# A change to a kernel

A Trainium2 kernel in raw Bass. Each change is traced through the code before it is run; then its result is given, and at the end why.

## The inputs

From the reference program:

~~~python
D_MODEL = 1024
BATCH = 1
SEQ = 512
DEPTH = 1
D_RNN = D_MODEL
RNN_BLOCKS = 16
RNN_BLOCK_W = D_RNN // RNN_BLOCKS
CONV_W = 4
LRU_C = 8.0
HEAD_DIM = 64
N_Q_HEADS = D_MODEL // HEAD_DIM
N_KV_HEADS = 4
GQA_GROUP = N_Q_HEADS // N_KV_HEADS
WINDOW = 128
ATTN_BLOCK = WINDOW
ROPE_THETA = 10000.0
Q_W = N_Q_HEADS * HEAD_DIM
KV_W = N_KV_HEADS * HEAD_DIM
D_FF = 4 * D_MODEL
PLE_DIM = 256
NORM_EPS = 1e-6
IN_WIDTHS = [D_RNN, D_RNN, Q_W, KV_W, KV_W, D_MODEL, D_MODEL]
IN_TOTAL = int(sum(IN_WIDTHS))
SPLIT_IDX = [int(v) for v in np.cumsum(IN_WIDTHS)[:-1]]
DEPTH_2 = 2
ROPE_THETA_2 = 500000.0
MAX_POS_OFFSET = 4096
A_HEAD_DIM = 64
A_HEADS = D_MODEL // (2 * A_HEAD_DIM)
A_ROT = A_HEAD_DIM // 4
A_PATTERNS = ((128, 1), (512, 4), (2048, 16))
B_HEADS = D_MODEL // 128
B_Q_LORA = 3 * D_MODEL // 8
B_KV_LORA = D_MODEL // 4
B_NOPE = 64
B_ROPE = 32
B_V = 64
C_HEAD_DIM = 64
C_HEADS = D_MODEL // (2 * C_HEAD_DIM)
C_ROT = C_HEAD_DIM // 4
CONV_WIDTH = 3
Q_BLOCK = 128
def setup_inputs(seed=0):
    out = dict(first_inputs(seed))
    for name, value in second_inputs(seed + 1).items():
        if name != "x":
            out[name + "_2"] = value
    return out
def setup_inputs(seed=0):
    import zlib
    import numpy as np
    out = dict(_drawn_inputs(seed))
    spreads = {}
    factors = {'g_mix': 8.0,
     'conv_b': 3.671,
     'b_rg': 8.0,
     'b_ig': 8.0,
     'q_gain': 8.0,
     'k_gain': 8.0,
     'sinks': 25.058,
     'g_mlp': 3.841,
     'g_ple': 64.0,
     'ab_q_norm_2': 44.296,
     'ab_w_q_up_2': 4.503,
     'ab_kv_norm_2': 64.0,
     'c_subln_2': 26.367,
     'ffn_conv_b_2': 8.0}
    for name, (base, spread) in spreads.items():
        noise = np.random.default_rng([zlib.crc32(name.encode()), seed]).standard_normal(out[name].shape)
        drawn = base * np.exp(spread * noise) if base else spread * noise
        out[name] = __import__('jax').numpy.asarray(drawn.astype(out[name].dtype))
    for name, factor in factors.items():
        out[name] = (out[name] * factor).astype(out[name].dtype)
    return out
~~~

## The kernel

This version passes the check below. Parts that the changes do not touch are left out, as marked.

~~~python
import math
from collections import deque
from contextlib import ExitStack
from itertools import chain
import numpy as np
import concourse.bass as bass
from concourse import mybir
ALU = mybir.AluOpType
ACT = mybir.ActivationFunctionType
AX = mybir.AxisListType
F32 = mybir.dt.float32
F32R = mybir.dt.float32r
I32 = mybir.dt.int32
P = 128
S = 512
D = 1024
KT = D // P
# ... lines 18 to 27 left out
C_HEADS = 8
ALPHA = 4 ** 0.25
RMS_EPS, LN_EPS = 1e-6, 1e-5
LRU_C = 8.0
LAMBDA_INIT = 0.8 - 0.6 * math.exp(-0.3)
MASKED = -float(2 ** 99)
# ... lines 34 to 37 left out
VEC_COLS = [("g_mix", KT), ("conv_w", 4 * KT), ("conv_b", KT), ("b_rg", KT), ("b_ig", KT), ("lam", KT),
# ... lines 39 to 42 left out
VEC_AT, N_VEC = {}, 0
for _name, _n in VEC_COLS:
    VEC_AT[_name] = N_VEC
    N_VEC += _n
MATS = ["ident", "ones", "ones_head", "swap_half", "swap_rot"]
class Engine:
    def __init__(self, engine, sem):
        self.engine, self.sem, self.count, self.waited, self.last = engine, sem, 0, {}, None
    def wait(self, *tokens):
        for t in tokens:
# ... lines 53 to 57 left out
            sem, value = t
            key = sem.name
            if self.waited.get(key, 0) < value:
                self.waited[key] = value
                self.engine.wait_ge(sem, value)
    def push(self, fn, after=()):
        self.wait(*after)
        self.last = fn(self.engine)
    def mark(self):
        self.count += 1
        self.last.then_inc(self.sem, 1)
        return (self.sem, self.count)
    def step(self, fn, after=()):
        self.push(fn, after)
        return self.mark()
class Loads:
    def __init__(self, sem):
        self.sem, self.count = sem, 0
    def load(self, eng, out, in_, after=()):
        self.count += 16
        eng.push(lambda e: e.dma_start(out, in_), after)
        eng.last.then_inc(self.sem, 16)
        return (self.sem, self.count)
class Buf:
    def __init__(self, ap):
        self.ap, self.ready, self.free, self.open, self.used = ap, [], [], False, 0
class Pair:
    def __init__(self, hi, lo):
        self.hi, self.lo, self.ready, self.free = hi, lo, [], []
def f32(ap):
    return ap.bitcast(F32)
def program(nc, ctx, dram, n_chunks):
    sb = lambda name, shape, dt=F32: ctx.enter_context(nc.sbuf_tensor(name, shape, dt))
    sem = lambda name: ctx.enter_context(nc.semaphore(name))
    pe, act = Engine(nc.tensor, sem("pe_done")), Engine(nc.scalar, sem("act_done"))
    dve, pool = Engine(nc.vector, sem("dve_done")), Engine(nc.gpsimd, sem("pool_done"))
# ... lines 94 to 109 left out
    vec = sb("vec", [P, N_VEC])
    mats = sb("mats", [P, len(MATS), P])
    ident_r = sb("ident_r", [P, P], F32R)
    small = sb("small", [P, 128])
    psum = [ctx.enter_context(nc.psum_tensor(f"bank{i}", [P, S], F32)) for i in range(8)]
    ACC = 2
# ... lines 116 to 124 left out
    cos_t, sin_t, rstd = Buf(cos_sb[:, :]), Buf(sin_sb[:, :]), Buf(rstd_sb[:, :])
    inv_cols = [Buf(inv_sb[:, i, :]) for i in range(4)]
    ident, ones, ones_head, swap_half, swap_rot = (mats[:, i, :] for i in range(len(MATS)))
    def col(name, i=0):
        return vec[:, VEC_AT[name] + i:VEC_AT[name] + i + 1]
    ld = {}
    def load(name, out, in_, after=(), queue=sp):
        if name not in ld:
            ld[name] = Loads(sem("load_" + name))
        return ld[name].load(queue, out, in_, after)
# ... lines 135 to 138 left out
    raw_slot = [Loads(sem(f"load_w{i}")) for i in range(RAW_SLOTS)]
# ... lines 140 to 157 left out
        free = [slot_used[s], chunk_loaded[c]]
# ... lines 159 to 190 left out
        s, at = slot_of[c], slice(j * P, (j + 1) * P)
# ... lines 192 to 197 left out
    def later(tiles, steps):
        put_off.append([tiles, steps])
    def flush():
        while put_off:
            put_off.pop(0)[1]()
    def products(jobs, operand, kts=None):
# ... lines 204 to 207 left out
        for i, kt in enumerate(kts):
            for name, nt, b in jobs:
                hi, lo, ends = weight(name, kt, nt)
# ... lines 211 to 219 left out
                if last:
                    done = (pe.sem, pe.count) if ends is not None else pe.mark()
# ... lines 222 to 237 left out
    def outputs(jobs, operand, use, kts=None, together=4):
        group = [(name, nt, acc(0, 6)) for name, nt in jobs[:together]]
        if group:
            run(products(group, operand, kts))
        for i, (_, _, b) in enumerate(group):
            use(i, b, b.ready[0])
        for i, (name, nt) in enumerate(jobs[together:], together):
            b = acc(0, 6)
            use(i, b, run(linear(name, nt, operand, b, kts)))
    def run(steps):
        while True:
            try:
                next(steps)
            except StopIteration as end:
                return end.value
    def weave(*streams):
        left = [[0, n, g, *(at or [0.0])] for g, n, *at in streams if g is not None]
        while left:
            s = min(left, key=lambda v: v[3] + (1 - v[3]) * (v[0] + 0.5) / v[1])
            s[0] += 1
            if next(s[2], "end") == "end":
                left.remove(s)
    ring_at, use_count = {}, [0]
    def ring(name, things):
        ring_at[name] = ring_at.get(name, -1) + 1
        return things[ring_at[name] % len(things)]
    def acc(first, last):
        b = min((b for b in bank[first:last] if not b.open), key=lambda b: b.used)
        use_count[0] += 1
        b.used = use_count[0]
        return b
    wait_vec = [got_vec]
    def split(src, ready, dst, lo_engine, hi_engine=None, rows=slice(0, P)):
        hi_engine = hi_engine or act
        free = list(dst.free)
        if hi_engine is act:
            r = act.step(lambda e: e.activation(dst.hi[rows], src[rows], ACT.Copy), [ready, free])
        else:
            r = dve.step(lambda e: e.tensor_copy(dst.hi[rows], src[rows]), [ready, free])
        q = lo_engine.step(lambda e: e.tensor_tensor(dst.lo[rows], src[rows], f32(dst.hi[rows]), ALU.subtract),
                           [ready, free, r])
# ... lines 279 to 284 stand in the diff
    small_ready = [pool.step(lambda e: e.memset(small[:, 0:1], RMS_EPS)),
                   pool.step(lambda e: e.memset(small[:, 1:2], LN_EPS))]
    class Moments:
        def __init__(self, parts):
            self.parts, self.k = parts, 0
        def add(self, src, ready):
            i = self.k % len(self.parts)
            eng, acc = (dve, pool)[i], self.parts[i]
            if self.k < len(self.parts):
                if eng is dve:
                    done = dve.step(lambda e: e.tensor_copy(acc.ap, src), [ready, acc.ready, acc.free])
                else:
                    done = act.step(lambda e: e.activation(acc.ap, src, ACT.Copy), [ready, acc.ready, acc.free])
            else:
                done = eng.step(lambda e: e.tensor_tensor(acc.ap, acc.ap, src, ALU.add), [ready, acc.ready])
# ... lines 300 to 302 left out
        def add_square(self, src, ready, tmp):
            i = self.k % len(self.parts)
            if self.k < len(self.parts):
                acc = self.parts[i]
                sq = act.step(lambda e: e.activation(acc.ap, src, ACT.Square), [ready, acc.ready, acc.free])
# ... lines 308 to 310 left out
            sq = act.step(lambda e: e.activation(tmp.ap, src, ACT.Square), [ready, tmp.ready, tmp.free])
            tmp.ready = [sq]
            tmp.free = [self.add(tmp.ap, [sq])]
# ... lines 314 to 324 left out
        def inverse_root(self, b, scale, eps, per_head=False, factor=None):
# ... lines 326 to 336 left out
    def root_of_columns(b, n, done, spread, scale, eps, factor=None):
        inv = ring("inv", inv_cols)
        iv = inv.ap[:, 0:4 * n]
        b.open = True
        w = act.step(lambda e: e.activation(iv, b.ap[:, 0:4 * n], ACT.Sqrt, bias=eps_col(eps), scale=scale), [done, inv.free, small_ready])
        w = dve.step(lambda e: e.reciprocal(iv, iv), [w])
        if factor is not None:
# ... lines 344 to 346 left out
        inv.free, spread.ready = [w], [w]
# ... lines 348 to 354 left out
    def rstd_from(mom, b, out, scale, eps, factor=None):
        transpose = mom.inverse_root(b, scale, eps, factor=factor)
        def end():
            transpose()
            w = act.step(lambda e: e.activation(out.ap, b.ap, ACT.Copy), [b.ready, out.ready, out.free])
            b.free, out.ready, out.free = [w], [w], []
        return end
    def rms_norm(gain, dst):
        mom = Moments([t[4], t[5]])
        def tile(k):
            tmp = ring("norm_t", t[0:2])
            g = dve.step(lambda e: e.tensor_scalar(tmp.ap, x[k].ap, col(gain, k), None, ALU.mult),
                         [x[k].ready, tmp.ready, tmp.free, wait_vec])
            x[k].free.append(g)
            tmp.ready, tmp.free = [g], split(tmp.ap, g, dst[k], dve if k % 2 else pool)
        def square(k):
            x[k].free.append(mom.add_square(x[k].ap, x[k].ready, ring("norm_s", t[2:4])))
        def finish():
            later(3, rstd_from(mom, bank[7], rstd, 1.0 / D, RMS_EPS))
        return tile, square, finish
    def add_to_x(n, b, done, x_scale=1.0):
        add = dve.step(lambda e: e.scalar_tensor_tensor(x[n].ap, x[n].ap, x_scale, b.ap, ALU.mult, ALU.add),
                       [x[n].ready, x[n].free, done])
        b.free = [add]
# ... lines 379 to 384 stand in the diff
        bank[7].free = [mean]
        for _ in range(FILLER_1):
            next(filler, None)
        sums = bank[6]
        for k in range(KT):
            eng = pool if k % 3 == 1 else dve
            c = eng.step(lambda e, k=k: e.tensor_tensor(x[k].ap, x[k].ap, mu.ap, ALU.subtract),
                         [mean, x[k].ready, x[k].free])
            mu.free.append(c)
            sq = ring("norm_s", t[2:6])
# ... lines 395 to 402 left out
        transpose = root_of_columns(sums, 1, done, sq, 1.0 / D, LN_EPS)
# ... lines 404 to 406 left out
        w = act.step(lambda e: e.activation(rstd.ap, bank[6].ap, ACT.Copy), [bank[6].ready, rstd.ready, rstd.free])
        bank[6].free = [w]
        for k in range(KT):
            eng = pool if k % 3 == 2 else dve
            c = eng.step(lambda e, k=k: e.tensor_tensor(x[k].ap, x[k].ap, rstd.ap, ALU.mult),
                         [w, x[k].ready, x[k].free])
            y = act.step(lambda e, k=k: e.activation(x[k].ap, x[k].ap, ACT.Identity,
                                                     bias=col(b, layer * KT + k), scale=col(g, layer * KT + k)),
                         [c, wait_vec])
            x[k].ready = [y]
            x[k].free = split(x[k].ap, y, dst[k], dve if k % 2 else pool, dve)
        run(filler)
    norm_tile, norm_square, norm_finish = rms_norm("g_mix", a)
    split_ahead(1)
    for k in range(KT):
        norm_tile(k)
        if k == 3:
# ... lines 424 to 449 stand in the diff
            return {"xr": t[p_], "r": t[2 + p_], "gl": t[4 + p_], "xc": t[6 + p_], "i": cos_t, "th": sin_t}
        def convolve(n, b, done):
            xr, xc = roles(n)["xr"], roles(n)["xc"]
            e1 = dve.step(lambda e: e.tensor_tensor(xr.ap, b.ap, rstd.ap, ALU.mult), [done, rstd.ready, xr.ready, xr.free])
            b.free = [e1]
            e2 = act.step(lambda e: e.activation(xc.ap, xr.ap, ACT.Identity, bias=col("conv_b", n),
                                                 scale=col("conv_w", 3 * KT + n)), [e1, xc.ready, xc.free, wait_vec])
            for d in (1, 2, 3):
                e2 = dve.step(lambda e: e.scalar_tensor_tensor(
                    xc.ap[:, d:S], xr.ap[:, 0:S - d], col("conv_w", (3 - d) * KT + n), xc.ap[:, d:S],
                    ALU.mult, ALU.add), [e2])
            xr.ready, xr.free = [e2], []
            xc.ready, xc.free = [e2], split(xc.ap, e2, qk[n % 2], pool)
        def gates(n):
            for name, dst, bias in (("w_rg", roles(n)["r"], "b_rg"), ("w_ig", roles(n)["i"], "b_ig")):
                b = acc(0, 6)
                done = run(linear(name, n, [qk[n % 2]], b))
                g = act.step(lambda e: e.activation(dst.ap, b.ap, ACT.Sigmoid, bias=col(bias, n)),
# ... lines 468 to 470 left out
        def recur(n):
            ro = roles(n)
            av, r, gl, xc, i_, th = ro["xr"], ro["r"], ro["gl"], ro["xc"], ro["i"], ro["th"]
            c_col = c_lru[:, n:n + 1]
            e1 = act.step(lambda e: e.activation(av.ap, r.ap, ACT.Exp, scale=c_col), [r.ready, av.ready, av.free, got_c_lru])
            e2 = act.step(lambda e: e.activation(th.ap, r.ap, ACT.Tanh, scale=c_col), [th.ready, th.free])
            wv = r
            e3 = dve.step(lambda e: e.tensor_tensor(wv.ap, av.ap, av.ap, ALU.mult), [e1, e2])
            e3 = dve.step(lambda e: e.scalar_tensor_tensor(wv.ap, wv.ap, 1.0, th.ap, ALU.add, ALU.mult), [e2, e3])
            e4 = dve.step(lambda e: e.tensor_tensor(i_.ap, i_.ap, xc.ap, ALU.mult), [i_.ready, xc.ready])
            xc.free.append(e4)
            e5 = act.step(lambda e: e.activation(wv.ap, wv.ap, ACT.Sqrt, scale=-1.0), [e3])
            e6 = pool.step(lambda e: e.tensor_tensor(i_.ap, i_.ap, wv.ap, ALU.mult), [e4, e5])
            wv.ready, wv.free = [e6], []
            e7 = dve.step(lambda e: e.tensor_tensor_scan(th.ap, av.ap, i_.ap, 0.0, ALU.mult, ALU.add), [e1, e3, e6])
# ... lines 486 to 491 left out
        for n in range(KT + 1):
# ... lines 493 to 498 left out
            if n < KT:
# ... lines 500 to 502 left out
                e1 = dve.step(lambda e: e.tensor_tensor(gl.ap, b.ap, rstd.ap, ALU.mult), [done, gl.ready, gl.free])
# ... lines 504 to 506 left out
        dst.ready = [load(f"rope{i}", dst.ap, dram["rope1"][i])]
# ... lines 508 to 518 left out
    got_gain = dve.step(lambda e: e.tensor_scalar(q_gain8, col("q_gain"), HD ** -0.5, None, ALU.mult), [wait_vec])
# ... lines 520 to 526 left out
        b.free = [d]
        src.free = [swapped, c]
        cos_t.free, sin_t.free = [c], [d]
        r = dve.step(lambda e: e.tensor_tensor(s1.ap, s1.ap, s0.ap, ALU.add), [c, d])
        s0.ready, s0.free = [r], []
        s1.ready, s1.free = [r], split(s1.ap, r, dst, pool)
    def head_values(src, parts):
        b = acc(0, 2)
        pe.wait(b.free, src.ready, got_mats)
# ... lines 536 to 539 left out
        seen = b.ap.rearrange("p (t d) -> p t d", t=4)
# ... lines 541 to 548 left out
        b.free = prev
# ... lines 550 to 552 left out
        at = stat_at[0]
        stat_at[0] = (at + 4) % 48
        return stats_sb[:, at:at + 4]
    def qkv_first(g):
# ... lines 557 to 560 left out
        for kind, j in [("k", 0)] + [("q", j) for j in range(4)] + [("v", 0)]:
# ... lines 562 to 568 left out
            e1 = dve.step(lambda e: e.tensor_tensor(s.ap, b.ap, rstd.ap, ALU.mult), [done, rstd.ready, s.ready, s.free])
# ... lines 570 to 575 left out
            def norm(mom=mom, s=s, kind=kind, j=j):
# ... lines 577 to 579 left out
                def scale():
# ... lines 581 to 629 left out
    def window_values(g, n, par):
        width, o = (1 if n == 0 else 2), bank[7]
        probs = [t[2 * par], t[2 * par + 1]]
        for cb in range(width):
# ... lines 634 to 648 left out
            product(o.ap, vv[par].hi[:, tt, :], vv[par].lo[:, tt, :], dst.hi, dst.lo,
# ... lines 650 to 653 left out
        if par == 1:
# ... lines 655 to 658 left out
            r = act.step(lambda e: e.activation(hi_out, oview, ACT.Copy), [done, q_free])
# ... lines 660 to 662 left out
        yield
    def window_attention(g):
        units = [(n, par) for n in range(4) for par in range(2)]
        for i in range(len(units) + 1):
# ... lines 667 to 671 left out
            while going:
                going = False
                for s in (soft, vals):
                    if next(s, "end") != "end":
                        going = True
                        yield
    window_out = [[], []]
    WINDOW_STEPS = 16 + 22
    def gate_b_early():
        for n in range(KT):
            b = acc(0, 2)
            done = yield from linear("w_gate_b", n, a, b)
            e1 = dve.step(lambda e: e.tensor_tensor(m[n].ap, b.ap, rstd.ap, ALU.mult), [done, m[n].ready, m[n].free])
            b.free = [e1]
            m[n].ready, m[n].free = [e1], []
            yield
    both_halves = [(0, slice(0, HD)), (1, slice(HD, P))]
    weave((qkv_first(0), 6 * KT))
    flush()
# ... lines 691 to 696 stand in the diff
        h[k].ready = window_out[k // 4]
    def gated_attention(n, b, done):
        e1 = dve.step(lambda e: e.tensor_tensor(m[n].ap, m[n].ap, b.ap, ALU.mult), [done, m[n].ready])
        b.free = [e1]
        m[n].ready, m[n].free = [e1], []
    for k in range(KT):
        m[k].ready = [act.step(lambda e: e.activation(m[k].ap, m[k].ap, ACT.Sigmoid), [m[k].ready])]
# ... lines 704 to 707 left out
    def gate_a(n, b, done):
        e1 = dve.step(lambda e: e.tensor_tensor(t[n].ap, b.ap, rstd.ap, ALU.mult), [done, t[n].ready, t[n].free])
        b.free = [e1]
        e1 = act.step(lambda e: e.activation(t[n].ap, t[n].ap, ACT.Sigmoid), [e1])
        t[n].ready, t[n].free = [e1], []
    def merge(n, b, done):
        e2 = dve.step(lambda e: e.tensor_tensor(t[n].ap, t[n].ap, b.ap, ALU.mult), [done, t[n].ready])
        b.free = [e2]
        e3 = dve.step(lambda e: e.tensor_tensor(m[n].ap, m[n].ap, t[n].ap, ALU.add), [e2, m[n].ready])
# ... lines 717 to 720 left out
    norm_tile, norm_square, norm_finish = rms_norm("g_mlp", h)
# ... lines 722 to 726 left out
    later(3, norm_finish)
    def rotary_tables(freq, sign, ang, n_, pos):
        c1, c2 = 6.28125, float(round((2 * math.pi - 6.28125) * 2 ** 21) / 2 ** 21)
        c3 = 2 * math.pi - c1 - c2
        edge = float(np.nextafter(np.float32(math.pi), np.float32(0)))
        raw_pos = pos.ap.bitcast(I32)
        got = load("pos", raw_pos, dram["positions"], [pos.free, pos.ready])
        w = dve.step(lambda e: e.tensor_copy(ang.ap, raw_pos), [got, ang.free, ang.ready])
        pos.ready, pos.free = [w], []
        w = dve.step(lambda e: e.tensor_scalar(ang.ap, ang.ap, freq, None, ALU.mult), [w, wait_vec])
        w = dve.step(lambda e: e.tensor_scalar(n_.ap, ang.ap, 1.0 / (2 * math.pi), None, ALU.mult), [w, n_.ready, n_.free])
        w = dve.step(lambda e: e.tensor_scalar(n_.ap, n_.ap, 12582912.0, None, ALU.add), [w])
        w = dve.step(lambda e: e.tensor_scalar(n_.ap, n_.ap, -12582912.0, None, ALU.add), [w])
        for c in (c1, c2, c3):
            w = dve.step(lambda e: e.scalar_tensor_tensor(ang.ap, n_.ap, -c, ang.ap, ALU.mult, ALU.add), [w])
        w = dve.step(lambda e: e.tensor_scalar(n_.ap, ang.ap, edge, -edge, ALU.min, ALU.max), [w])
        s = act.step(lambda e: e.activation(sin_t.ap, n_.ap, ACT.Sin), [w, sin_t.ready, sin_t.free])
        w = dve.step(lambda e: e.tensor_scalar(ang.ap, ang.ap, math.pi / 2, None, ALU.add), [w])
        w = dve.step(lambda e: e.tensor_scalar(n_.ap, ang.ap, math.pi, -2 * math.pi, ALU.is_gt, ALU.mult), [w, s])
        w = dve.step(lambda e: e.tensor_tensor(ang.ap, ang.ap, n_.ap, ALU.add), [w])
        n_.ready, n_.free = [w], []
        w = dve.step(lambda e: e.tensor_scalar(ang.ap, ang.ap, edge, -edge, ALU.min, ALU.max), [w])
        c = act.step(lambda e: e.activation(cos_t.ap, ang.ap, ACT.Sin), [w, cos_t.ready, cos_t.free])
        s = dve.step(lambda e: e.tensor_scalar(sin_t.ap, sin_t.ap, sign, None, ALU.mult), [s])
        ang.ready, ang.free = [c], []
        cos_t.ready, sin_t.ready = [c], [s]
        cos_t.free, sin_t.free = [], []
    def load_p(rows):
        for k in range(PLE_KT):
            got = load("p", m[7].ap, rows[k * P:(k + 1) * P, :], [m[7].free, m[7].ready])
            m[7].ready, m[7].free = [got], split(m[7].ap, got, qk[k], pool)
    def squared_relu(j, b, done):
        s = ring("ffn", t[0:4])
        e1 = dve.step(lambda e: e.scalar_tensor_tensor(s.ap, b.ap, 0.0, rstd.ap, ALU.max, ALU.mult),
                      [done, s.ready, s.free, rstd.ready])
        b.free = [e1]
        e2 = act.step(lambda e: e.activation(s.ap, s.ap, ACT.Square), [e1])
        s.ready, s.free = [e2], split(s.ap, e2, a[j], dve)
    load_p(dram["p0"])
    ple_tile, ple_square, ple_finish = rms_norm("g_ple", h)
    N_GRP = D_FF1 // D
    for grp in range(N_GRP):
# ... lines 769 to 775 left out
        if grp == 1:
            rotary_tables(col("freq_ac"), col("sign_ac"), t[5], t[6], t[7])
    def project_p(layer, n_from, n_to):
        for n in range(n_from, n_to):
            c = acc(0, 6)
            done = yield from linear(f"w_ple_proj{layer}", n, qk[0:2], c)
            e = act.step(lambda e: e.activation(m[n].ap, c.ap, ACT.Copy), [done, m[n].ready, m[n].free])
            c.free = [e]
            m[n].ready, m[n].free = [e], []
            yield
    def embed(layer, src, dst, scaled):
        def gate(n, b, done):
            g = ring("ple", t[0:2])
            if scaled:
                e1 = dve.step(lambda e: e.tensor_tensor(g.ap, b.ap, rstd.ap, ALU.mult), [done, g.ready, g.free, rstd.ready])
# ... lines 791 to 797 left out
            e3 = dve.step(lambda e: e.tensor_tensor(x[n].ap, x[n].ap, g.ap, ALU.add), [e2, x[n].ready, x[n].free])
            g.ready, g.free = [e3], []
            x[n].ready, x[n].free = [e3], []
            if dst is not None:
                x[n].free = split(x[n].ap, e3, dst[n], dve if n % 2 else pool)
        outputs([(f"w_ple_gate{layer}", n) for n in range(KT)], src, gate)
    later(3, ple_finish)
# ... lines 805 to 817 stand in the diff
        mask_ready += [r, q]
    def softmax_map(q, k, rows, probs, mask=False, combine=None):
        waiting = None
        for qt in range(4):
            b = ring("scores", bank[ACC:5])
            pe.wait(b.free, q.ready, k.ready)
            cols = slice(qt * P, (qt + 1) * P)
            product(b.ap, q.hi[rows, cols], q.lo[rows, cols], k.hi[rows], k.lo[rows], True, not mask)
            if mask:
                pe.wait(mask_ready)
                pe.push(lambda e: e.matmul(b.ap, ident_r[:, :], mask_hi[:, qt, :], start=False, stop=False))
                pe.push(lambda e: e.matmul(b.ap, ident_r[:, :], mask_lo[:, qt, :], start=False, stop=True))
# ... lines 830 to 834 left out
            p_t = probs[qt] if combine is None else ring("second", m[6:8])
            e2 = act.step(lambda e: e.activation(p_t.ap, b.ap, ACT.Exp, bias=nm, accum_out=z), [e1, p_t.ready, p_t.free])
            b.free = [e2]
            p_t.ready, p_t.free = [e2], []
            def normalise(z=z, p_t=p_t, first=probs[qt], e2=e2):
                e3 = dve.step(lambda e: e.reciprocal(z, z), [e2])
                if combine is None:
                    e4 = dve.step(lambda e: e.tensor_scalar(p_t.ap, p_t.ap, z, None, ALU.mult), [e3])
                    p_t.ready = [e4]
                else:
                    e3 = dve.step(lambda e: e.tensor_tensor(z, z, combine[0], ALU.mult), [e3, combine[1]])
                    e4 = dve.step(lambda e: e.scalar_tensor_tensor(first.ap, p_t.ap, z, first.ap, ALU.mult, ALU.add),
                                  [e3, first.ready])
                    first.ready, p_t.ready = [e4], [e4]
            if waiting is not None:
                waiting()
            waiting = normalise
            if qt < 3:
                yield
        waiting()
        yield
    def times_values(probs, v, o, first, last, room=pt):
        behind, moved = len(room) - 1, []
        for ct in range(4 + behind):
# ... lines 859 to 869 left out
            if ct >= behind:
                c = ct - behind
                src = moved[c]
                if c == 0 and first:
                    pe.wait(*o.free)
                pe.wait(src.ready, v.ready)
# ... lines 876 to 881 left out
        o.free = split(o.ap, o.ready, dst, dve)
    def qkv_of(prefix, n, dst, values, s0, s1):
# ... lines 884 to 887 left out
        for kind in ("q", "k", "v"):
# ... lines 889 to 891 left out
            else:
                b = acc(0, ACC)
                done = yield from linear(prefix + kind, n, a if prefix == "ab_" else h, b)
            s = ring("qkv", m[0:2]) if kind != "v" else values
            e1 = act.step(lambda e: e.activation(s.ap, b.ap, ACT.Copy, scale=HD ** -0.5 if kind == "q" else 1.0),
# ... lines 897 to 899 left out
            if kind != "v":
                later(3, lambda s=s, kind=kind: rotate(s, dst[kind == "k"], swap_rot, s0, s1()))
            yield
    def qkv_mixture(u):
        yield from qkv_of("ab_", u, qk[2 * (u % 2):2 * (u % 2) + 2], m[6 + u % 2], m[2], lambda: ring("rot1", m[3:5]))
    def mixture_softmax(i):
        pair, rows = (i // 2) % 2, slice((i % 2) * HD, (i % 2 + 1) * HD)
        return softmax_map(qk[2 * pair], qk[2 * pair + 1], rows, t[4 * (i % 2):4 * (i % 2) + 4], mask=True)
    def mixture_values(i):
        yield from times_values(t[4 * (i % 2):4 * (i % 2) + 4], vv[i % 2], bank[7], i % 2 == 0, i % 2 == 1)
        if i % 2:
            evacuate(bank[7], h[i // 2])
    def latents():
        for i in range(QL + KVL + 1):
            b = acc(0, ACC)
            done = yield from linear("ab_latent", i, a, b)
            e1 = act.step(lambda e: e.activation(m[i].ap, b.ap, ACT.Copy), [done, m[i].ready, m[i].free])
# ... lines 917 to 920 left out
            yield
    def gain_latent(mom, i, gain, at):
        sq = mom.add_square(m[i].ap, m[i].ready, m[6])
        g = dve.step(lambda e: e.tensor_scalar(m[i].ap, m[i].ap, col(gain, at), None, ALU.mult), [m[i].ready, sq, wait_vec])
        m[i].ready, m[i].free = [g], []
    pt_more = [*pt, Pair(mask_hi[:, 2, :], mask_lo[:, 2, :])]
    def half_of(steps, n):
        for _ in range(n):
            if next(steps, "end") == "end":
# ... lines 930 to 946 stand in the diff
        kv_mom = Moments([rstd_kv])
        for i in range(QL, QL + KVL):
            gain_latent(kv_mom, i, "kv_norm", i - QL)
# ... lines 950 to 955 stand in the diff
                rstd_from(kv_mom, kv_total, rstd_kv, 1.0 / KV_LORA, RMS_EPS)]
        yield
        yield
        for end in ends:
            end()
        yield
    def qkv_latent(hh):
        q_dst, k_dst = qk[2 * (hh % 2)], qk[2 * (hh % 2) + 1]
        b = acc(0, ACC)
        s = m[0]
        done = yield from linear("ab_q_up", hh, a[0:QL], b)
        e1 = dve.step(lambda e: e.tensor_tensor(s.ap, b.ap, rstd.ap, ALU.mult), [done, s.ready, s.free, rstd.ready])
        b.free = [e1]
        s.ready = [e1]
        r = rotate_rows(s, m[1])
        s.ready, s.free = [r], split(s.ap, r, q_dst, pool, rows=slice(0, B_DIM))
        yield
        b2 = acc(0, ACC)
        s2 = m[2 + hh % 2]
        done = yield from linear("ab_kv_up", hh, a[QL:QL + KVL], b2)
        e1 = dve.step(lambda e: e.tensor_tensor(s2.ap, b2.ap, rstd_kv.ap, ALU.mult), [done, s2.ready, s2.free, rstd_kv.ready])
        rstd_kv.free = [e1]
# ... lines 978 to 985 stand in the diff
    def latent_values(i):
        yield from times_values(t[4 * (i % 2):4 * (i % 2) + 4], vv[i % 2], bank[7], i % 2 == 0, i % 2 == 1, pt_more)
        if i % 2:
            evacuate(bank[7], h[4 + i // 2])
# ... lines 990 to 998 stand in the diff
            if slot % 2 == 0:
                main = qkv_mixture(slot // 2)
            part, steps = (half_of(main, PAIR_STEPS // 2) if slot % 2 == 0 else main), PAIR_STEPS // 2
        elif slot == N_A:
            flush()
            rotary_tables(col("freq_b"), col("sign_b"), cos_t, m[6], rstd)
            q_mom = Moments([rstd])
            part, steps = latents(), LATENT_STEPS
# ... lines 1007 to 1024 stand in the diff
            later(2, lambda u=slot // 2 - 1: head_values(m[6 + u % 2], [(1, slice(HD, P))]))
        if slot == N_A:
            head_values(m[7], [(1, slice(HD, P))])
        if N_A < slot <= N_A + B_HEADS:
            j = slot - N_A - 1
            later(1, lambda j=j: head_values(m[2 + j % 2], [(j % 2, slice(HD, P))]))
        if slot == N_A + 1:
            return_slots(EXTRA_A)
            slot_used[EXTRA_A] = pt_more[2].free = [(pe.sem, pe.count)]
    def project_norm(name, layer, src, dst, p_rows, first):
        mom = Moments([t[0], t[1]])
        load_p(p_rows)
        def add(n, b, done):
            add_to_x(n, b, done, ALPHA)
            if n < KT - 1:
                x[n].free = [mom.add(x[n].ap, x[n].ready)]
        for _, n, b in first:
            add(n, b, b.ready[0])
# ... lines 1043 to 1049 stand in the diff
            bias = col("ffn_conv_b", layer * FT2 + ft)
            e1 = act.step(lambda e: e.activation(s.ap, b.ap, ACT.Identity, bias=bias, scale=taps[1]),
                          [done_g, s.ready, s.free, wait_vec])
            e1 = dve.step(lambda e: e.scalar_tensor_tensor(s.ap[:, 1:S], b.ap[:, 0:S - 1], taps[0], s.ap[:, 1:S], ALU.mult, ALU.add), [e1])
            e1 = dve.step(lambda e: e.scalar_tensor_tensor(s.ap[:, 0:S - 1], b.ap[:, 1:S], taps[2], s.ap[:, 0:S - 1], ALU.mult, ALU.add), [e1])
            b.free = [e1]
            e1 = act.step(lambda e: e.activation(s.ap, s.ap, ACT.Gelu_apprx_tanh), [e1])
            c = up()
            e2 = dve.step(lambda e: e.tensor_tensor(s.ap, s.ap, c.ap, ALU.mult), [e1, c.ready])
            c.free = [e2]
            s.ready, s.free = [e2], split(s.ap, e2, hidden[j], dve)
        mom = Moments([t[0], t[1]])
        gate, up = f"ffn_gate{layer}", f"ffn_up{layer}"
        for g0 in range(0, FT2, KT):
            n_j = min(KT, FT2 - g0)
            at = 0
            if g0 == 0:
                jobs = [(name, ft, acc(0, 6)) for name in (gate, up) for ft in range(2)]
                run(products(jobs, src))
                for at in range(2):
                    hidden_tile(at, at, jobs[at][2], jobs[at][2].ready, lambda: jobs[2 + at][2])
                at = 2
            for j in range(at, n_j):
                b, c = acc(0, 6), acc(0, 6)
                done_g = run(linear(gate, g0 + j, src, b))
                def queue_up():
                    run(linear(up, g0 + j, src, c))
                    return c
                hidden_tile(j, g0 + j, b, done_g, queue_up)
            def add_down(n, b, done, first=g0 == 0, last=g0 + n_j == FT2):
                add_to_x(n, b, done, ALPHA if first else 1.0)
# ... lines 1081 to 1092 stand in the diff
    pt_more[2].free = list(slot_used[EXTRA_B])
    lam_raw = m[6].ap[:, 0:4 * HD]
    got = load("lambda", lam_raw, dram["c_lambda"], [m[6].ready, m[6].free])
    lv = lam_raw.rearrange("p (a b d) -> p a b d", a=2, b=2)
    lam_prod = m[7].ap[:, 0:2 * HD].rearrange("p (a d) -> p a d", a=2)
    lam2, neg_lam = small[:, 3:5], small[:, 5:6]
    w = dve.step(lambda e: e.tensor_tensor(lam_prod, lv[:, :, 0, :], lv[:, :, 1, :], ALU.mult), [got, m[7].ready, m[7].free])
    w = dve.step(lambda e: e.tensor_reduce(lam2, lam_prod, AX.X, ALU.add), [w])
    m[6].ready, m[7].ready = [w], [w]
    w = act.step(lambda e: e.activation(lam2, lam2, ACT.Exp), [w])
    w = dve.step(lambda e: e.tensor_tensor(neg_lam, lam2[:, 1:2], lam2[:, 0:1], ALU.subtract), [w])
    got_lam = dve.step(lambda e: e.tensor_scalar(neg_lam, neg_lam, -LAMBDA_INIT, None, ALU.add), [w])
    subln = small[:, 6:7]
    got_subln = dve.step(lambda e: e.tensor_scalar(subln, col("subln"), 1.0 - LAMBDA_INIT, None, ALU.mult), [wait_vec])
    def qkv_diff(hh):
        yield from qkv_of("c_", hh, qk[2 * (hh % 2):2 * (hh % 2) + 2], m[2], m[3], lambda: rstd)
    def diff_values_split(hh):
        b, s, v = acc(0, ACC), m[2], vv[hh % 2]
# ... lines 1111 to 1114 left out
        s.free = [done]
        view = Pair(v.hi.rearrange("p t d -> p (t d)"), v.lo.rearrange("p t d -> p (t d)"))
        view.free = v.free
        b.free = split(b.ap, done, view, dve)
        v.ready, v.free = view.ready, []
    def diff_softmax(hh):
        q, k = qk[2 * (hh % 2)], qk[2 * (hh % 2) + 1]
        probs = t[4 * (hh % 2):4 * (hh % 2) + 4]
        yield from softmax_map(q, k, slice(0, HD), probs)
        yield from softmax_map(q, k, slice(HD, P), probs, combine=(neg_lam, got_lam))
    def diff_values(hh):
        yield from times_values(t[4 * (hh % 2):4 * (hh % 2) + 4], vv[hh % 2], bank[7], True, True, pt_more)
        o, mom = m[4], Moments([m[5]])
        e1 = act.step(lambda e: e.activation(o.ap, bank[7].ap, ACT.Copy), [bank[7].ready, o.ready, o.free])
        o.ready, o.free = [e1], []
        bank[7].free = [e1]
        mom.add_square(o.ap, e1, None)
        def norm():
            b = acc(5, 7)
            transpose = mom.inverse_root(b, 1.0 / P, LN_EPS)
            def scale():
                transpose()
                e3 = dve.step(lambda e: e.scalar_tensor_tensor(o.ap, o.ap, subln, b.ap, ALU.mult, ALU.mult), [b.ready, o.ready, got_subln])
# ... lines 1138 to 1163 stand in the diff
    for k in range(KT):
        stored.load(sp, dram["out"][k * P:(k + 1) * P, :], x[k].ap, [x[k].ready])
    sp.wait((stored.sem, stored.count))
    return order
def build(nc, dram, n_chunks):
    with ExitStack() as ctx:
        return program(nc, ctx, dram, n_chunks)
def n_weight_tiles():
    first = KT * (2 * KT + 8 + 2 + 2 + 2 * KT) + 2 * KT + 3 * KT * KT + 2 * KT * D_FF1 // P + KT * KT + PLE_KT * KT
    mixer_ab = KT * (12 + QL + KVL + 1) + B_HEADS * (QL + KVL) + KT * KT
    mixer_c = KT * 3 * C_HEADS + KT * KT
    return first + mixer_ab + mixer_c + 2 * (3 * KT * FT2 + KT * KT + PLE_KT * KT)
def kernel(**inputs):
    import concourse.bacc as bacc
    from concourse.bass_utils import run_bass_kernel_spmd as run
# ... lines 1179 to 1191 left out
    at = np.cumsum([0, D, D, D, 4 * HD, 4 * HD, D, D])
    part = [w_in[:, at[i]:at[i + 1]] for i in range(7)]
# ... lines 1194 to 1200 left out
    qup_cols = np.concatenate([np.concatenate([np.arange(B_DIM), B_NOPE + swap]) + hh * B_DIM for hh in range(B_HEADS)])
    cq = arr["c_w_qkv_2"][0]
    matrices = {
        "w_in_x": part[0], "w_in_g": part[1], "w_q": part[2][:, q_cols], "w_k": part[3], "w_v": part[4],
# ... lines 1205 to 1233 left out
    vec = np.ascontiguousarray(np.concatenate([tiles(columns[n]) for n, _ in VEC_COLS], axis=1))
# ... lines 1235 to 1250 left out
    seen = np.zeros((S, S))
    for window, dil in ((128, 1), (512, 4), (2048, 16)):
        seen += (tq % dil == tk % dil) & (abs(tq // dil - tk // dil) <= window // (2 * dil))
    mask = np.where(seen > 0, np.log(np.maximum(seen, 1)), MASKED).astype(np.float32).reshape(4, P, S)
# ... lines 1255 to 1263 left out
    handle = {n: nc.dram_tensor("in_" + n, v.shape, mybir.dt.from_np(v.dtype), kind="ExternalInput").ap() for n, v in arrays.items()}
    weights = nc.dram_tensor("in_weights", (n_chunks, P, CHUNK_TILES * P), F32, kind="ExternalInput").ap()
    dram = dict(handle)
    dram["weights"] = lambda c: weights[c]
    for n in ("sinks", "c_lambda", "positions"):
        one = handle[n]
        dram[n] = bass.AP(tensor=one.tensor, offset=one.offset, ap=[[0, P], [1, arrays[n].shape[1]]])
    dram["out"] = nc.dram_tensor("out", (D, S), F32, kind="ExternalOutput").ap()
# ... lines 1272 to 1281 left out
~~~

## The check

Each version is built for the chip and then run in the instruction-level simulator with its race detector on. The run must end, and the outputs must be finite and agree with the reference within bounds. A version can fail by a data race, a semaphore race, a deadlock, NaN or inf, wrong values, a read of memory that it has not written, or a refusal by the build. The simulator fills memory that was never written with NaN and refuses most reads of bytes that still belong to an earlier tile.

## Change 1, to the kernel above

~~~diff
--- before.py
+++ after.py
@@ -279,6 +279,7 @@
         dst.ready = [r, q]
         dst.free = []
         return [r, q]
+    root_warm = small[:, 7:8]
     EPS_AT = {RMS_EPS: 0, LN_EPS: 1}
     def eps_col(eps):
         return small[:, EPS_AT[eps]:EPS_AT[eps] + 1]
@@ -379,6 +380,7 @@
         x[n].ready, x[n].free = [add], []
     def layer_norm_x(mom, g, b, layer, dst, filler):
         mom.total(bank[7], x[KT - 1])
+        act.step(lambda e: e.activation(root_warm, eps_col(LN_EPS), ACT.Sqrt), [small_ready])
         mu = t[6]
         mean = act.step(lambda e: e.activation(mu.ap, bank[7].ap, ACT.Copy, scale=1.0 / D), [bank[7].ready, mu.ready, mu.free])
         mu.ready, mu.free = [mean], []
@@ -424,26 +426,7 @@
             split_ahead(1)
     for k in range(KT):
         norm_square(k)
-    later(3, norm_finish)
-    ATANH_TERMS = 9
-    lam = vec[:, VEC_AT["lam"]:VEC_AT["lam"] + KT]
-    sm = lambda i: small[:, 8 + KT * i:8 + KT * (i + 1)]
-    lam_abs, lam_e, lam_s, lam_s2, lam_acc, c_lru = (sm(i) for i in range(6))
-    w = dve.step(lambda e: e.tensor_scalar(lam_abs, lam, -1.0, None, ALU.mult), [wait_vec])
-    w = dve.step(lambda e: e.tensor_tensor(lam_abs, lam_abs, lam, ALU.max), [w])
-    w = act.step(lambda e: e.activation(lam_e, lam_abs, ACT.Exp, scale=-1.0), [w])
-    w = dve.step(lambda e: e.tensor_scalar(lam_s, lam_e, 2.0, None, ALU.add), [w])
-    w = dve.step(lambda e: e.reciprocal(lam_s, lam_s), [w])
-    w = dve.step(lambda e: e.tensor_tensor(lam_s, lam_s, lam_e, ALU.mult), [w])
-    w = dve.step(lambda e: e.tensor_tensor(lam_s2, lam_s, lam_s, ALU.mult), [w])
-    w = dve.step(lambda e: e.memset(lam_acc, 1.0 / (2 * ATANH_TERMS - 1)), [w])
-    for i in range(ATANH_TERMS - 2, -1, -1):
-        w = dve.step(lambda e: e.tensor_tensor(lam_acc, lam_acc, lam_s2, ALU.mult), [w])
-        w = dve.step(lambda e, i=i: e.tensor_scalar(lam_acc, lam_acc, 1.0 / (2 * i + 1), None, ALU.add), [w])
-    w = dve.step(lambda e: e.tensor_tensor(lam_acc, lam_acc, lam_s, ALU.mult), [w])
-    w = dve.step(lambda e: e.tensor_scalar(lam_acc, lam_acc, -2.0 * LRU_C, None, ALU.mult), [w])
-    w = dve.step(lambda e: e.tensor_scalar(c_lru, lam, 0.0, LRU_C, ALU.min, ALU.mult), [w])
-    got_c_lru = dve.step(lambda e: e.tensor_tensor(c_lru, c_lru, lam_acc, ALU.add), [w])
+    later(10, norm_finish)
     def recurrent_branch():
         def roles(n):
             p_ = n % 2
@@ -691,6 +674,25 @@
     weave((qkv_first(1), 6 * KT), (window_attention(0), WINDOW_STEPS))
     flush()
     weave((gate_b_early(), KT * KT), (window_attention(1), WINDOW_STEPS))
+    ATANH_TERMS = 9
+    lam = vec[:, VEC_AT["lam"]:VEC_AT["lam"] + KT]
+    sm = lambda i: small[:, 8 + KT * i:8 + KT * (i + 1)]
+    lam_abs, lam_e, lam_s, lam_s2, lam_acc, c_lru = (sm(i) for i in range(6))
+    w = dve.step(lambda e: e.tensor_scalar(lam_abs, lam, -1.0, None, ALU.mult), [wait_vec])
+    w = dve.step(lambda e: e.tensor_tensor(lam_abs, lam_abs, lam, ALU.max), [w])
+    w = act.step(lambda e: e.activation(lam_e, lam_abs, ACT.Exp, scale=-1.0), [w])
+    w = dve.step(lambda e: e.tensor_scalar(lam_s, lam_e, 2.0, None, ALU.add), [w])
+    w = dve.step(lambda e: e.reciprocal(lam_s, lam_s), [w])
+    w = dve.step(lambda e: e.tensor_tensor(lam_s, lam_s, lam_e, ALU.mult), [w])
+    w = dve.step(lambda e: e.tensor_tensor(lam_s2, lam_s, lam_s, ALU.mult), [w])
+    w = dve.step(lambda e: e.memset(lam_acc, 1.0 / (2 * ATANH_TERMS - 1)), [w])
+    for i in range(ATANH_TERMS - 2, -1, -1):
+        w = dve.step(lambda e: e.tensor_tensor(lam_acc, lam_acc, lam_s2, ALU.mult), [w])
+        w = dve.step(lambda e, i=i: e.tensor_scalar(lam_acc, lam_acc, 1.0 / (2 * i + 1), None, ALU.add), [w])
+    w = dve.step(lambda e: e.tensor_tensor(lam_acc, lam_acc, lam_s, ALU.mult), [w])
+    w = dve.step(lambda e: e.tensor_scalar(lam_acc, lam_acc, -2.0 * LRU_C, None, ALU.mult), [w])
+    w = dve.step(lambda e: e.tensor_scalar(c_lru, lam, 0.0, LRU_C, ALU.min, ALU.mult), [w])
+    got_c_lru = dve.step(lambda e: e.tensor_tensor(c_lru, c_lru, lam_acc, ALU.add), [w])
     return_slots(EXTRA_A)
     slot_used[EXTRA_A] = [(pe.sem, pe.count)]
     for k in range(KT):
@@ -805,13 +807,13 @@
     run(project_p(0, 0, KT))
     flush()
     retire_slots(EXTRA_A, EXTRA_B)
+    got_mask = [load(f"mask{qt}", t[2 + qt].ap, dram["mask"][qt], [t[2 + qt].free, t[2 + qt].ready]) for qt in range(4)]
     embed(0, h, a, True)
     mask_ready = []
     assert not any(slot_of[c] >= SPLIT_SLOTS for c in range(len(order) // CHUNK_TILES, len(chunk_split)))
     for qt in range(4):
-        mt = ring("mask", t[2:4])
+        mt, got = t[2 + qt], got_mask[qt]
         used = slot_used[EXTRA_A if qt < 2 else EXTRA_B]
-        got = load("mask", mt.ap, dram["mask"][qt], [mt.free, mt.ready, mask_ready[-2:]])
         r = act.step(lambda e: e.activation(mask_hi[:, qt, :], mt.ap, ACT.Copy), [got, used])
         q = pool.step(lambda e: e.tensor_tensor(mask_lo[:, qt, :], mt.ap, f32(mask_hi[:, qt, :]), ALU.subtract), [r, got, used])
         mt.ready, mt.free = [q], [r]
@@ -930,17 +932,17 @@
                 return
             yield
     PE_ROWS, ROT_ROWS = slice(B_NOPE, B_DIM), slice(B_DIM, P)
-    def rotate_rows(s, scratch):
-        c = dve.step(lambda e: e.tensor_tensor(scratch.ap[PE_ROWS], s.ap[ROT_ROWS], sin_t.ap[ROT_ROWS], ALU.mult),
+    def rotate_rows(s, scratch, eng=pool):
+        c = eng.step(lambda e: e.tensor_tensor(scratch.ap[PE_ROWS], s.ap[ROT_ROWS], sin_t.ap[ROT_ROWS], ALU.mult),
                      [s.ready, sin_t.ready, scratch.ready, scratch.free])
-        d = dve.step(lambda e: e.tensor_tensor(s.ap[PE_ROWS], s.ap[PE_ROWS], cos_t.ap[PE_ROWS], ALU.mult), [s.ready, cos_t.ready])
-        r = dve.step(lambda e: e.tensor_tensor(s.ap[PE_ROWS], s.ap[PE_ROWS], scratch.ap[PE_ROWS], ALU.add), [c, d])
+        d = eng.step(lambda e: e.tensor_tensor(s.ap[PE_ROWS], s.ap[PE_ROWS], cos_t.ap[PE_ROWS], ALU.mult), [s.ready, cos_t.ready])
+        r = eng.step(lambda e: e.tensor_tensor(s.ap[PE_ROWS], s.ap[PE_ROWS], scratch.ap[PE_ROWS], ALU.add), [c, d])
         scratch.ready, scratch.free = [r], []
         cos_t.free, sin_t.free = [d], [c]
         return r
     kpe, kpe_raw, rstd_kv = a[QL + KVL], m[QL + KVL], m[7]
     def norm_latents():
-        r = rotate_rows(kpe_raw, m[6])
+        r = rotate_rows(kpe_raw, m[6], dve)
         for i in range(QL):
             m[i].free = split(m[i].ap, m[i].ready, a[i], pool if i % 2 else dve)
         yield
@@ -950,6 +952,7 @@
             m[i].free = split(m[i].ap, m[i].ready, a[i], pool if i % 2 else dve)
             yield
         kpe_raw.ready, kpe_raw.free = [r], split(kpe_raw.ap, r, kpe, dve, rows=PE_ROWS)
+        yield
         yield
         q_total, kv_total = acc(0, ACC), acc(0, ACC)
         ends = [rstd_from(q_mom, q_total, rstd, 1.0 / Q_LORA, RMS_EPS, factor=B_DIM ** -0.5),
@@ -978,8 +981,9 @@
         b2.free = [e1]
         k_free = list(k_dst.free)
         s2.ready, s2.free = [e1], split(s2.ap, e1, k_dst, pool, rows=slice(0, B_NOPE))
-        for part, src in ((k_dst.hi, kpe.hi), (k_dst.lo, kpe.lo)):
-            k_dst.ready.append(act.step(lambda e: e.activation(part[PE_ROWS], f32(src[PE_ROWS]), ACT.Copy), [k_free, kpe.ready]))
+        if hh < 2:
+            for part, src in ((k_dst.hi, kpe.hi), (k_dst.lo, kpe.lo)):
+                k_dst.ready.append(act.step(lambda e: e.activation(part[PE_ROWS], f32(src[PE_ROWS]), ACT.Copy), [k_free, kpe.ready]))
         yield
     def latent_softmax(i):
         return softmax_map(qk[2 * (i % 2)], qk[2 * (i % 2) + 1], slice(0, B_DIM), t[4 * (i % 2):4 * (i % 2) + 4])
@@ -990,9 +994,10 @@
     N_A, N_AB = 8, 8 + B_HEADS
     PAIR_STEPS, LATENT_STEPS, HEAD_STEPS = 3 * KT, (QL + KVL + 1) * KT, QL + KVL
     main, pending = None, None
-    def first_two(name, src):
-        jobs = [(name, n, acc(0, ACC)) for n in range(2)]
+    def outputs_ahead(name, src, n_from, n_to, lo, hi):
+        jobs = [(name, n, acc(lo, hi)) for n in range(n_from, n_to)]
         return jobs, products(jobs, src)
+    AHEAD_1, AHEAD_2 = 2, 3
     for slot in range(N_AB + 3):
         part, steps = None, 1
         if slot < N_A:
@@ -1007,18 +1012,20 @@
         elif slot < N_A + 1 + B_HEADS:
             part, steps = qkv_latent(slot - N_A - 1), 2 * HEAD_STEPS
             if slot == N_A + 1:
-                part, steps = chain(norm_latents(), part), 3 * HEAD_STEPS
+                part, steps = chain(norm_latents(), part), 3 * HEAD_STEPS + 1
         elif slot == N_A + 1 + B_HEADS:
             flush()
-            out_jobs, out_steps = first_two("ab_w_out", h)
-            part, steps = half_of(out_steps, KT), KT
+            jobs_1, steps_1 = outputs_ahead("ab_w_out", h, 0, AHEAD_1, 0, ACC)
+            part, steps = half_of(steps_1, KT), KT
         else:
-            part, steps = out_steps, KT
+            jobs_2, steps_2 = outputs_ahead("ab_w_out", h, AHEAD_1, AHEAD_1 + AHEAD_2, ACC, 5)
+            part = chain(half_of(steps_1, (KT - 1) * AHEAD_1 - KT), half_of(steps_2, (KT - 1) * AHEAD_2))
+            steps = (KT - 1) * (AHEAD_1 + AHEAD_2) - KT
         soft = slot - 2
         vals = slot - 3
         softmax = None if not 0 <= soft < N_AB else mixture_softmax(soft) if soft < N_A else latent_softmax(soft - N_A)
         values = None if not 0 <= vals < N_AB else mixture_values(vals) if vals < N_A else latent_values(vals - N_A)
-        weave((part, steps), (softmax, 4), (values, 10 if slot == N_AB + 2 else 5, 0.12))
+        weave((part, steps), (softmax, 4), (values, 8 if slot == N_AB + 2 else 5, 0.12))
         if slot % 2 == 1 and slot < N_A:
             later(2, lambda u=slot // 2: head_values(m[6 + u % 2], [(0, slice(0, HD))]))
         if slot % 2 == 0 and 2 <= slot < N_A:
@@ -1043,7 +1050,7 @@
         at = len(first)
         outputs([(name, n) for n in range(at, KT)], src, lambda i, b, done: add(at + i, b, done), together=0)
         layer_norm_x(mom, "ln_mix_g", "ln_mix_b", layer, dst, project_p(layer + 1, 0, KT // 2))
-    def conv_ffn(layer, src, hidden):
+    def conv_ffn(layer, src, hidden, meanwhile=lambda: None):
         def hidden_tile(j, ft, b, done_g, up):
             s = ring("ffn", t[2:6])
             taps = [col("ffn_conv_w", (layer * 3 + i) * FT2 + ft) for i in range(3)]
@@ -1081,12 +1088,15 @@
                 if last and n < KT - 1:
                     x[n].free = [mom.add(x[n].ap, x[n].ready)]
             outputs([(f"ffn_down{layer}", n) for n in range(KT)], hidden[0:n_j], add_down, list(range(g0, g0 + n_j)))
+            if g0 == 0:
+                meanwhile()
         layer_norm_x(mom, "ln_ffn_g", "ln_ffn_b", layer, src, project_p(layer + 1, KT // 2, KT))
+    run(steps_1)
+    run(steps_2)
     return_slots(EXTRA_B)
     slot_used[EXTRA_B] = [(pe.sem, pe.count)]
-    project_norm("ab_w_out", 0, h, a, dram["p1"], out_jobs)
-    rotary_tables(col("freq_ac"), col("sign_ac"), t[6], m[6], m[7])
-    conv_ffn(0, a, h)
+    project_norm("ab_w_out", 0, h, a, dram["p1"], jobs_1 + jobs_2)
+    conv_ffn(0, a, h, lambda: rotary_tables(col("freq_ac"), col("sign_ac"), t[6], m[6], m[7]))
     retire_slots(EXTRA_B)
     embed(1, a, h, False)
     assert not any(slot_of[c] == EXTRA_B for c in range(len(order) // CHUNK_TILES, len(chunk_split)))
@@ -1138,26 +1148,31 @@
                 o.ready, b.free = [e3], [e3]
                 o.free = split(o.ap, e3, a[hh], pool)
             later(2, scale)
-        later(2, norm)
+        later(3, norm)
         yield
     for slot in range(C_HEADS + 2):
         if slot < C_HEADS:
             part, steps = qkv_diff(slot), 3 * KT
         elif slot == C_HEADS:
             flush()
-            out_jobs, out_steps = first_two("c_w_out", a)
-            part, steps = half_of(out_steps, KT), KT
+            jobs_1, steps_1 = outputs_ahead("c_w_out", a, 0, AHEAD_1, 0, ACC)
+            part, steps = half_of(steps_1, KT), KT
         else:
-            flush()
-            part, steps = out_steps, KT
+            jobs_2, steps_2 = outputs_ahead("c_w_out", a, AHEAD_1, AHEAD_1 + AHEAD_2, ACC, 5)
+            part = chain(half_of(steps_1, (KT - 2) * AHEAD_1 - KT), half_of(steps_2, (KT - 2) * AHEAD_2),
+                         half_of(steps_1, AHEAD_1), half_of(steps_2, AHEAD_2))
+            steps = (KT - 1) * (AHEAD_1 + AHEAD_2) - KT
         weave((part, steps),
               (diff_softmax(slot - 1) if 0 <= slot - 1 < C_HEADS else None, 8),
-              (diff_values(slot - 2) if 0 <= slot - 2 < C_HEADS else None, 30 if slot == C_HEADS + 1 else 6))
+              (diff_values(slot - 2) if 0 <= slot - 2 < C_HEADS else None, 11 if slot == C_HEADS + 1 else 6))
         if slot < C_HEADS:
             later(2, lambda hh=slot: diff_values_split(hh))
+    flush()
+    run(steps_1)
+    run(steps_2)
     return_slots(EXTRA_B)
     slot_used[EXTRA_B] = [(pe.sem, pe.count)]
-    project_norm("c_w_out", 1, a, h, dram["p2"], out_jobs)
+    project_norm("c_w_out", 1, a, h, dram["p2"], jobs_1 + jobs_2)
     conv_ffn(1, h, a)
     embed(2, h, None, False)
     stored = Loads(sem("stored"))
~~~

### Trace

1. The hunks, in order.
- `root_warm = small[:, 7:8]`: new name, column 7 of `small`.
- `layer_norm_x`: new ScalarE Sqrt from `eps_col(LN_EPS)` into `root_warm`.
- `later(3, norm_finish)` becomes `later(10, ...)`; the `c_lru` block leaves this place.
- The block returns after the third `weave`; `small` columns 8 to 55.
- Mask loads move ahead of `embed(0, ...)`: `t[2..5]`, semaphores `load_mask0..3`.
- `rotate_rows` takes `eng`, default `pool`; `norm_latents` keeps `dve` and gains one `yield`.
- `qkv_latent`: the `kpe` copy only for `hh < 2`.
- `outputs_ahead`: two jobs in banks 0 to 1, three in banks 2 to 4; step counts change.
- `conv_ffn` gains `meanwhile`, which carries `rotary_tables`; `run(steps_1)`, `run(steps_2)`.
- `diff_values`: `later(3, norm)`; the last slot loses its leading `flush()`.

2. `root_warm`. Columns in use on printed lines: 0 and 1 (eps), 3:5 `lam2`, 5 `neg_lam`, 6 `subln`, 8 upward `sm`. Column 7 is free. The read of column 1 waits on `small_ready`. The write is issued four times, all on ScalarE. Is write after write ordered? The next ScalarE token is `mean`, and later steps of the same norm wait on tokens derived from it; ScalarE itself waits in `y` on `c`, which follows `w`, a later `pe`/`act` count. The count on `act_done` is cumulative, so each later warm-up stands behind a completed earlier one. Nothing reads the column.

3. `later(10, norm_finish)`. The countdown lives in left-out lines of `products`. The first job of `qkv_first(0)` is `k`, with KT = 8 weight tiles, so its evacuation `tensor_tensor(s.ap, b.ap, rstd.ap ...)` could be traced after 8 tiles, before a countdown of 10 ends. That holds for the passing code too in another form: `norm_finish` itself only queues `later(3, rstd_from(...))`, and `rstd_from` is evaluated at tile 3, its end at tile 6, inside 8. With 10, the end comes at tile 13. Does the first reader of `rstd` come before tile 13?

4. The printed call is `weave((qkv_first(0), 6 * KT))`: six kinds (k, four q, v) of 8 tiles each, 48 steps. Lines 557 to 560 stand before the loop over kinds and lines 562 to 568 inside it; both are left out. If every kind ran as a separate `linear`, `e1` for `k` would be traced after tile 8 with `rstd.ready` still `[]`, and it would read unwritten `rstd_sb`. If the left-out lines run several jobs together through `products`, as `outputs` does with `together=4` (32 tiles before the first `use`), tile 13 falls well inside. The deciding lines are left out; this point stays open.

5. The moved `c_lru` block. `c_lru` and `got_c_lru` are closure names of `recur`, resolved at call time. `recurrent_branch` has no printed call before line 696: the three weaves run `qkv_first`, `window_attention`, `gate_b_early`. The call lies in lines 704 to 707 or later, after the new place. The removed waits were only `wait_vec` and the chain `w`, and they move with it. Columns 8 to 55 have no other printed writer; `stats_sb` is a separate name.

6. Mask loads. Each waits on `t[2+qt].free` and `.ready` as they stand before `embed(0)`. Does `embed` touch `t[2..5]`? Its ring is `t[0:2]`, `outputs` uses banks, `split` writes `a[n]`. `ple_finish` would read `t[4]`, `t[5]` (`Moments([t[4], t[5]])`), but `flush()` precedes the loads; one flush pops the nested `later` as well, since `while put_off` repeats. Whether `total`/`inverse_root` record their reads in the `free` of `t[4]`, `t[5]` is left out; the earlier reuse of those tiles as `gl` does not prove it. Each load has its own semaphore, waited at 16, so no count is shared. After the loop `mt.ready, mt.free = [q], [r]` guards the later use as `probs`.

7. `rotate_rows` on GpSimd. Operands `m[0]`, `m[1]`, `sin_t`, `cos_t` are SBUF, so no PSUM access. With B_NOPE = 64, B_DIM = 96: `PE_ROWS` = 64:96, `ROT_ROWS` = 96:128. `c` reads two inputs at partition 96 and writes at partition 64, all quadrant starts, inputs equal. The Trainium skill, GPSIMD Engine Reference, states that for ordinary compute each core works on its own 16 partitions; whether an output start may differ from the input start there, the Trainium skill does not say. This is a possible refusal, not a shown one. The same page warns that consecutive Pool instructions are no barrier; `r` waits `[c, d]` through `pool.wait`, which emits `wait_ge` on `pool_done`. Write after read: `d` overwrites `s[64:96]`, `c` reads `s[96:128]`, disjoint. `cos_t.free = [d]` overwrites earlier tokens: the DVE tokens from `norm_latents` are replaced by Pool tokens; Pool's `d` waits `e1` on DVE, issued later than the DVE rotation, so the cumulative count covers it.

8. `if hh < 2`. `k_dst` is `qk[1]` for even heads, `qk[3]` for odd. hh = 0 and 1 write rows 64:96 of both. For hh = 2 to 7 `split` writes rows 0:64 only; `q_dst` is `qk[0]` or `qk[2]`. Does anything else write `qk[1]` or `qk[3]` meanwhile? `load_p` writes `qk[0:2]`, but in `project_norm`, after the loop. Ordering: `split` replaces `dst.ready` with `[r, q]`; PE already waited on the copies at heads 0 and 1 in `pe.wait(b.free, q.ready, k.ready)`. The rows persist and are covered.

9. `outputs_ahead`, mixer AB. N_AB = 16. Slot 17: 8 steps of `steps_1`, two jobs, kt 0 to 3, `h[0..3]`, complete. Slot 18: 6 more steps, kt 4 to 6; then 21 steps of `steps_2`, kt 0 to 6. `h[6]` is evacuated at vals = 13, slot 16; `h[7]` at vals = 15, slot 18; kt 7 waits for `run`. In slot 18 soft = 16, so no softmax uses banks 2 to 4. `acc(2, 5)` picks least-used thrice, updating `used`, giving three distinct banks. Their `free` holds the Exp tokens; the wait on it sits in left-out lines of `products`. `values` uses bank 7 and left-out transposes, by the bank map 5 and 6. `outputs` then takes `acc(0, 6)` after the five adds, each setting `b.free`.

10. Mixer C, slot 9. `steps_1`: 4 steps, kt 4, 5; `steps_2`: 18 steps, kt 0 to 5; then kt 6. `a[6]` comes from `diff_values(6)` in slot 8: `later(3, norm)`, then `later(2, scale)`, five tiles, against 22 tiles before kt 6. `diff_values(7)` rewrites `m[4]`, `m[5]` at its end, about step 9 of 11 against 27, long after those five tiles. `a[7]` is completed before `run`. In a middle slot the five tiles fall early in 24 steps, and the next write of `o` comes near the end of six value steps.

11. `rotary_tables` in `meanwhile`. It uses `t[6]`, `m[6]`, `m[7]`; the FFN ring is `t[2:6]`, moments `t[0]`, `t[1]`. `project_p(1, 4, 8)` writes `m[4..7]` later, waiting `.ready`, `.free`, which the rotation sets. `mu = t[6]` waits `ang.ready = [c]`. `pos` waits the `split` tokens from `load_p`.

12. Weighing. No printed line shows a fault. Open points: the first `rstd` reader against tile 13 (unwritten read, left-out lines), and the GpSimd output at another start partition (refusal). The riskiest new access is the Pool rotation into `m[1][64:96]`, ordered by `[s.ready, sin_t.ready, scratch.ready, scratch.free]` and `[c, d]`. The forecast is a pass, with moderate confidence.

Verdict before the run: it passes the check (chance of passing: 62 in 100).

### Result

The version failed with a data race.

~~~text
RaceCondition: Serialization hazard (Pool instruction with Q7 core 6 reading SBUF partitions 96-111 then Pool instruction with Q7 core 0 reading SBUF partitions 96-111): the earlier instruction is Pool instruction #273 and engine Pool is only synchronized with Pool instructions through #271 when the current instruction issues; two Q7 cores both reading, or both writing, the same 16 SBUF partitions at the same time can corrupt data and hang the Pool engine (seen on trn2 hardware). Make the Pool engine wait for the earlier instruction's completion before it issues the current one.
Earlier instruction:
I-10453 :  PL TensorTensor wait:S[act_done]>=672 out=[dt.float32r@w_lo_set:[[3072, 128], [1, 1024]]] in=[dt.float32@w_raw_set+2048:[[3072, 128], [1, 1024]], dt.float32@w_hi_set:[[3072, 128], [1, 1024]]] op=AluOpType.subtract  update:S[pool_done]++1
Current instruction:
I-10498 :  PL TensorTensor wait:S[pool_done]>=266 out=[dt.float32@m_tiles_set+262656:[[4096, 32], [1, 512]]] in=[dt.float32@m_tiles_set+393216:[[4096, 32], [1, 512]], dt.float32@sin_sb_set+49152:[[512, 32], [1, 512]]] op=AluOpType.mult  update:S[pool_done]++1
~~~

## Trying a fix

The earlier instruction, #273, is a weight subtraction over 128 partitions: core 6 reads 96-111. The current one is `c` in `rotate_rows`, reading `m[0]` and `sin_t` from partition 96. Cores are counted from that start, so core 0 reads 96-111 too. Its data tokens give only `pool_done>=266`, synchronized through #271, so both reads may overlap. The default `eng=pool` set this off; step 7 checked tokens for data, not two cores sharing partitions.

`c` must wait for every earlier Pool step. Its own wait list is the place, because weight steps are traced between heads. Afterwards `d` writes with the same core mapping as `c` and reads 64:96 where `c` reads 96:128, `r` waits on `[c, d]`, and the following `split` subtraction waits on `r`. The `norm_latents` call stays on `dve`; no printed line added by the change outside `rotate_rows` has this slip.

~~~diff
--- before.py
+++ after.py
@@ -935,5 +935,5 @@
     def rotate_rows(s, scratch, eng=pool):
         c = eng.step(lambda e: e.tensor_tensor(scratch.ap[PE_ROWS], s.ap[ROT_ROWS], sin_t.ap[ROT_ROWS], ALU.mult),
-                     [s.ready, sin_t.ready, scratch.ready, scratch.free])
+                     [s.ready, sin_t.ready, scratch.ready, scratch.free, (eng.sem, eng.count)])
         d = eng.step(lambda e: e.tensor_tensor(s.ap[PE_ROWS], s.ap[PE_ROWS], cos_t.ap[PE_ROWS], ALU.mult), [s.ready, cos_t.ready])
         r = eng.step(lambda e: e.tensor_tensor(s.ap[PE_ROWS], s.ap[PE_ROWS], scratch.ap[PE_ROWS], ALU.add), [c, d])
~~~

`c` now waits on the count of the last marked Pool step, which covers #273 and every marked step before each head's rotation. The tail is already held through `r`. The wait names only increments of instructions issued earlier on the same engine, so it adds no cycle. A Pool push without a mark in a left-out line, issued after the last marked step, would escape it, and the later output and convolution changes have not yet been reached; both look unlikely to fail. Chance of passing: 83 in 100.

The patched version passed the check.

The run confirms that the wait on the last marked Pool step, with the rest of change 1 kept, satisfies the check; the patched version was not run on a chip. The patch cures the fault and gives up the overlap of `c` with earlier Pool work. The sentence that `c` "must wait for every earlier Pool step" asks for more than the rule: only an earlier step in which a different core reads, or writes, the same 16 partitions as `c` has to be complete. For the `dve` call in `norm_latents` the same token only adds a wait on DVE's own last step, which this fault did not require. That weight steps come "between heads" rests on left-out lines; the message shows one pair.

## Why change 1 failed

The rule comes from the message: two Q7 cores may not both read, or both write, the same 16 partitions at once. It holds even where the two Pool instructions share no buffer, so tokens kept for data do not cover it. Before change 1 the rotation ran on `dve`, and the printed Pool splits start at partition 0. The message reports corruption and hangs on trn2; the chip was not run.

The trace in hindsight. Step 7 reached the instruction and misread the hazard: "This is a possible refusal, not a shown one." It took the shifted start as a question of legality and checked order only among `c`, `d`, `r` and their own buffers, never against the Pool instruction issued before `c`.

Step 12 is false in "No printed line shows a fault": `PE_ROWS` and `ROT_ROWS` start at 64 and 96 on `pool`, and `c` has no wait on the latest `pool.count`. It also calls the rotation "ordered by" token lists that cover data dependencies only. The build did not refuse the shifted output. The other open point, `later(10, norm_finish)`, stands unchanged in the patched version, which passed, so it is no fault for this check. In step 10, "about step 9 of 11" has no printed count of yields behind it.

To carry over. When Pool compute instructions have operands that start at different partitions, count the Q7 cores from each operand's start. Where two different cores would both read, or both write, the same 16 partitions, check that the later instruction waits for the earlier one's completion, even where they share no buffer.
